# A change to a kernel

A Trainium2 kernel in Tile for eight cores. Each change is traced through the code before it is run; then its result is given, and at the end why.

## The inputs

From the reference program:

~~~python
D_MODEL = 1024
BATCH = 1
SEQ = 1024
DEPTH = 1
MIX_WIDTH = D_MODEL
ATT_WIDTH = MIX_WIDTH // 2
GMLP_WIDTH = MIX_WIDTH - ATT_WIDTH
ATT_HEAD_DIM = 64
N_ATT_HEADS = ATT_WIDTH // ATT_HEAD_DIM
N_GMLP_GROUPS = 8
GMLP_GROUP_DIM = GMLP_WIDTH // N_GMLP_GROUPS
CHUNK = 128
Q_BLOCK = 128
D_FF = 2816
CONV_WIDTH = 3
EPS = 1e-6
Q_END = ATT_WIDTH
K_END = 2 * ATT_WIDTH
V_END = 3 * ATT_WIDTH
U_END = V_END + GMLP_WIDTH
G_END = U_END + GMLP_WIDTH
IN_COLS = G_END + N_ATT_HEADS
kernel_name = "fox_gmlp_convffn_hybrid"
_drawn_inputs = setup_float32
def setup_float32(seed: int = 0) -> dict:
    key = jax.random.key(0)
    ks = jax.random.split(key, 16)
    f32 = jnp.float32
    x = jax.random.normal(ks[0], (BATCH, SEQ, D_MODEL), f32)
    norm_mix_g = 1.0 + 0.02 * jax.random.normal(ks[1], (DEPTH, D_MODEL), f32)
    w_in = jax.random.normal(ks[2], (DEPTH, D_MODEL, IN_COLS), f32) * D_MODEL ** -0.5
    b_forget = 2.0 + 0.5 * jax.random.normal(ks[3], (DEPTH, N_ATT_HEADS), f32)
    gmlp_norm_g = 1.0 + 0.02 * jax.random.normal(ks[4], (DEPTH, GMLP_WIDTH), f32)
    w_spatial = jax.random.normal(ks[5], (DEPTH, N_GMLP_GROUPS, CHUNK, CHUNK), f32) * CHUNK ** -0.5
    b_spatial = 1.0 + 0.1 * jax.random.normal(ks[6], (DEPTH, N_GMLP_GROUPS, CHUNK), f32)
    w_out = jax.random.normal(ks[7], (DEPTH, MIX_WIDTH, D_MODEL), f32) * MIX_WIDTH ** -0.5
    norm_ffn_g = 1.0 + 0.02 * jax.random.normal(ks[8], (DEPTH, D_MODEL), f32)
    w_up = jax.random.normal(ks[9], (DEPTH, D_MODEL, 2 * D_FF), f32) * D_MODEL ** -0.5
    conv_w = jax.random.normal(ks[10], (DEPTH, CONV_WIDTH, 2 * D_FF), f32) * CONV_WIDTH ** -0.5
    conv_b = 0.01 * jax.random.normal(ks[11], (DEPTH, 2 * D_FF), f32)
    w_down = jax.random.normal(ks[12], (DEPTH, D_FF, D_MODEL), f32) * D_FF ** -0.5
    norm_final_g = 1.0 + 0.02 * jax.random.normal(ks[13], (D_MODEL,), f32)
    return {"x": x, "norm_mix_g": norm_mix_g, "w_in": w_in, "b_forget": b_forget,
            "gmlp_norm_g": gmlp_norm_g, "w_spatial": w_spatial, "b_spatial": b_spatial,
            "w_out": w_out, "norm_ffn_g": norm_ffn_g, "w_up": w_up, "conv_w": conv_w,
            "conv_b": conv_b, "w_down": w_down, "norm_final_g": norm_final_g}
def setup_float32(seed=0):
    import zlib
    import numpy as np
    out = dict(_drawn_inputs(seed))
    spreads = {}
    factors = {'norm_mix_g': 3.543,
     'gmlp_norm_g': 8.0,
     'norm_ffn_g': 4.552,
     'conv_b': 22.153,
     'norm_final_g': 7.537}
    for name, (base, spread) in spreads.items():
        noise = np.random.default_rng([zlib.crc32(name.encode()), seed]).standard_normal(out[name].shape)
        drawn = base * np.exp(spread * noise) if base else spread * noise
        out[name] = __import__('jax').numpy.asarray(drawn.astype(out[name].dtype))
    for name, factor in factors.items():
        out[name] = (out[name] * factor).astype(out[name].dtype)
    return out
def setup_inputs():
    return {k: jnp.asarray(v).astype(jnp.bfloat16) for k, v in setup_float32(0).items()}
~~~

## The kernel

This version passes the check below. Parts that the changes do not touch are left out, as marked.

~~~python
import concourse.bass as bass
from concourse import mybir
from concourse.libnrt import PhysicalAddress
from concourse.replica_groups import get_dma_mask_from_physical, logical_to_physical_core_id
from concourse.kernels.custom_comms.mesh import tile_mesh_allgather_device, tile_mesh_alltoall_device
AF = mybir.ActivationFunctionType
ALU = mybir.AluOpType
AX = mybir.AxisListType
BF = mybir.dt.bfloat16
F32 = mybir.dt.float32
G8 = [list(range(8))]
EPS = 1e-6
NEG = -1.0e30
def input_shard_spec():
    eight = ("core_a", "core_b", "hbm")
    return {
        "w_spatial": (None, eight, None, None),
        "b_spatial": (None, eight, None),
        "gmlp_norm_g": (None, eight),
        "b_forget": (None, eight),
    }
def kernel(tc, ins, outs):
# ... lines 23 to 29 left out
    E = mybir.EngineType
    with tc.sbuf_pool(name="sb", bufs=1) as sb, tc.sbuf_pool(name="wk", bufs=2) as wk, tc.psum_pool(
        name="pp", bufs=8
    ) as pp, tc.manual_schedule(engines={E.PE, E.Activation, E.DVE, E.SP}):
        TAGS = {"ps": 4, "nat": 3, "po": 1}
        def ps(dt=F32, shape=(128, 512), tag="ps"):
            return pp.tile(list(shape), dt, tag=tag, name=tag, bufs=TAGS[tag])
        identf = sb.tile([128, 128], F32, name="identf")
        ident = sb.tile([128, 128], BF, name="ident")
        triu = sb.tile([128, 128], F32, name="triu")
        onesf = sb.tile([128, 128], F32, name="onesf")
        onesb = sb.tile([1, 128], BF, name="onesb")
        maskq = sb.tile([128, 128], BF, name="maskq")
        pairs = sb.tile([128, 128], F32, name="pairs")
        quads = sb.tile([128, 128], F32, name="quads")
        epst = sb.tile([128, 1], F32, name="epst")
        mhalf = sb.tile([128, 64], F32, name="mhalf")
        zb = sb.tile([128, 512], BF, name="zb")
        w_in_sb = sb.tile([128, 8, 321], BF, name="w_in_sb", tag="early0")
        w_out_sb = sb.tile([128, 8, 1024], BF, name="w_out_sb")
        w_up_sb = sb.tile([128, 8, 768], BF, name="w_up_sb")
        w_dn_sb = [sb.tile([128, 3, 1024], BF, name=f"wd{r}") for r in range(6)] + [None, None]
        xt = sb.tile([128, 4, 1024], BF, name="xt", tag="early1")
        xrp = sb.tile([128, 512], BF, name="xrp")
        xr = [sb.tile([128, 512], BF, name=f"xr{h}") for h in range(2)]
        rows = sb.tile([8, 128], BF, name="rows")
        rows2 = sb.tile([9, 128], BF, name="rows2")
        prow = sb.tile([1, 1024 + 65], BF, name="prow")
        cw = sb.tile([4, 768], BF, name="cw")
        wsp = sb.tile([128, 128], BF, name="wsp")
        gate = sb.tile([1, 8], BF, name="gate")
        gatef = sb.tile([1, 1], F32, name="gatef")
# ... lines 62 to 78 left out
        def constants():
            nc.gpsimd.affine_select(out=maskq[:], in_=zb[:, 0:128], compare_op=ALU.is_ge, fill=NEG, base=0,
                                    pattern=[[-1, 128]], channel_multiplier=1)
            nc.gpsimd.affine_select(out=triu[:], in_=onesf[:], compare_op=ALU.is_ge, fill=0.0, base=0,
                                    pattern=[[1, 128]], channel_multiplier=-1)
            for m, n in ((pairs, 64), (quads, 32)):
                for a in range(0, 128, n):
                    nc.gpsimd.tensor_copy(m[a:a + n, :].rearrange("p (b f) -> p b f", f=n),
                                          identf[a:a + n, a:a + n].unsqueeze(1).to_broadcast([n, 128 // n, n]))
        def load_xrp():
            for c in range(2):
                nc.sync.dma_start(out=xrp[c * 64:(c + 1) * 64, :],
                                  in_=x[bass.ds(pid * 64 + 512, 64), c * 512:(c + 1) * 512])
        def load_xr(h):
            v = x[bass.ds(pid * 64 + h * 512, 64), :].rearrange("(q p) (c n) -> c p q n", q=2, c=4)
            for c in range(4):
                nc.sync.dma_start(out=xr[h][c * 32:(c + 1) * 32, :].rearrange("p (q n) -> p q n", q=2), in_=v[c])
        w_in_v = w_in.rearrange("(t p) c -> p t c", p=128)
        def load_w_in():
            nc.sync.dma_start(out=w_in_sb[:, :, 320:321], in_=w_in_v[:, :, bass.ds(pid + 2560, 1)])
            for dst, src in ((128, 1536), (192, 2048), (256, 1024), (0, 0), (64, 512)):
                if dst == 192:
                    load_xrp()
                nc.sync.dma_start(out=w_in_sb[:, :, dst:dst + 64], in_=w_in_v[:, :, bass.ds(pid * 64 + src, 64)])
        nc.gpsimd.dma_start(out=prow[:, 0:64], in_=ins["gmlp_norm_g"][:, :])
        nc.gpsimd.dma_start(out=prow[:, 64:65], in_=ins["b_forget"][:, :])
        def late_loads():
            nc.gpsimd.dma_start(out=wsp[:], in_=ins["w_spatial"][0, 0])
            nc.gpsimd.dma_start(out=prow[:, 65:65 + 1024], in_=ins["norm_final_g"][:].unsqueeze(0))
        def load_rows2():
            nc.sync.dma_start(out=rows2[0:8, :], in_=ins["norm_ffn_g"][0].rearrange("(t p) -> t p", p=128))
            nc.sync.dma_start(out=rows2[8:9, :], in_=ins["b_spatial"][0])
        def load_cw():
            for a in range(2):
                nc.sync.dma_start(out=cw[0:3, a * 384:(a + 1) * 384],
                                  in_=ins["conv_w"][0][:, bass.ds(ff0 + a * 2816, 384)])
                nc.sync.dma_start(out=cw[3:4, a * 384:(a + 1) * 384],
                                  in_=ins["conv_b"][0:1, bass.ds(ff0 + a * 2816, 384)])
        def load_w_out(r0, r1):
            for r in range(r0, r1, 4):
                for a in range(2):
                    w_o = w_out[a * 512 + r * 64:a * 512 + r * 64 + 256, :].rearrange("(r p) n -> p r n", p=64)
                    nc.sync.dma_start(out=w_out_sb[a * 64:(a + 1) * 64, r:r + 4], in_=w_o)
        def load_w_up(a):
            w_up_v = w_up.rearrange("(t p) c -> p t c", p=128)
            nc.sync.dma_start(out=w_up_sb[:, :, a * 384:(a + 1) * 384],
                              in_=w_up_v[:, :, bass.ds(ff0 + a * 2816, 384)])
        def load_w_dn(r0, r1):
            for r in range(r0, r1):
                if r >= 6:
                    w_dn_sb[r] = sb.tile([128, 3, 1024], BF, name=f"wd{r}", tag=f"early{r - 6}")
                if r < 7:
                    nc.sync.dma_start(out=w_dn_sb[r][:, 0:2, :],
                                      in_=w_down[r * 384:r * 384 + 256, :].rearrange("(t p) n -> p t n", p=128))
                    nc.sync.dma_start(out=w_dn_sb[r][:, 2, :], in_=w_down[r * 384 + 256:r * 384 + 384, :])
                else:
                    nc.sync.dma_start(out=w_dn_sb[r][:, 2, :], in_=w_down[2688:2816, :])
        def hold(i, ap):
            nc.sync.dma_start(out=gate[:, i:i + 1], in_=ap)
        par = sb.tile([128, 17], F32, name="par")
        bc65 = sb.tile([128, 65], F32, name="bc65")
        wsT = sb.tile([128, 128], BF, name="wsT")
        def params0():
            p0 = ps()
            nc.tensor.matmul(p0[:, 0:8], lhsT=rows[:], rhs=ident[0:8, 0:8], start=True, stop=True)
            nc.vector.tensor_copy(par[:, 0:8], p0[:, 0:8])
        def params1():
            p1 = ps()
            nc.tensor.matmul(p1[:, 0:65], lhsT=onesb[:], rhs=prow[:, 0:65], start=True, stop=True)
            nc.tensor.matmul(p1[:, 65:74], lhsT=rows2[:], rhs=ident[0:9, 0:9], start=True, stop=True)
            nc.vector.tensor_copy(par[:, 8:17], p1[:, 65:74])
            nc.vector.tensor_scalar(bc65[:, 0:64], p1[:, 0:64], 8.0, None, ALU.mult)
            nc.vector.tensor_copy(bc65[:, 64:65], p1[:, 64:65])
            p2 = ps(BF, (128, 1024))
            nc.tensor.transpose(p2[:, 0:128], wsp[:], ident[:])
            nc.vector.tensor_tensor(wsT[:], p2[:, 0:128], triu[:], ALU.mult)
        qa = sb.tile([66, 1024], BF, name="qa")
        ka = sb.tile([66, 1024], BF, name="ka")
        vaug = sb.tile([128, 8, 65], BF, name="vaug")
        uv = sb.tile([128, 8, 128], BF, name="uv")
        z = sb.tile([128, 8], F32, name="z")
        nlf = sb.tile([128, 8], F32, name="nlf")
        pref = sb.tile([128, 9], F32, name="pref")
        chl = sb.tile([128, 8, 2], BF, name="chl")
        mixN = [sb.tile([128, 4, 128], BF, name=f"mixN{h}") for h in range(2)]
        mixT = [sb.tile([128, 512], BF, name=f"mixT{h}") for h in range(2)]
        mixr = [sb.tile([128, 8, 64], BF, name=f"mixr{h}") for h in range(2)]
        h2 = [sb.tile([128, 512], F32, name=f"h2_{h}") for h in range(2)]
        hs0 = sb.tile([128, 512], BF, name="hs0")
        hs = [sb.tile([128, 512], BF, name=f"hsend{h}") for h in range(2)]
        xT = [sb.tile([128, 8, 512], BF, name=f"xT{h}", tag=f"xT{h}") for h in range(2)]
        rsr = [sb.tile([128, 8, 64], F32, name=f"rsr{h}") for h in range(2)]
        hr = [sb.tile([128, 8, 512], BF, name=f"hrecv{h}") for h in range(2)]
        hc = sb.tile([128, 6, 2 + 1024], BF, name="hc")
        acts = [sb.tile([128, 3, 512], BF, name=f"acts{h}") for h in range(2)]
        actr = [sb.tile([128, 8, 3, 64], BF, name=f"actr{h}") for h in range(2)]
        osend = [sb.tile([128, 2, 256], BF, name=f"os{h}") for h in range(2)]
        gfinq = sb.tile([128, 256], BF, name="gfinq")
        cwT = sb.tile([128, 6, 4], F32, name="cwT")
        def fills():
            nc.vector.memset(pref[:, 0:1], 0.0)
            nc.gpsimd.memset(qa[64:66, :], 1.0)
            nc.gpsimd.memset(vaug[:, :, 64:65], 1.0)
            nc.gpsimd.memset(hc[:, :, 0:2], 0.0)
        def rstd(dst, ms):
            nc.scalar.activation(dst, ms, AF.Ln, bias=epst[:])
            nc.scalar.activation(dst, dst, AF.Exp, scale=-0.5)
        def rstd_pool(dst, ms, dim=1):
            nc.vector.tensor_scalar(dst, ms, EPS * dim, None, ALU.add)
            nc.gpsimd.tensor_tensor(dst, dst, mhalf[:, 0:dst.shape[-1]], ALU.pow)
        def mean_sq(src, s1):
            junk = wk.tile([128, 512], BF, name="junk2", tag="junk2")
            nc.scalar.activation(junk[:, 0:src.shape[-1]], src, AF.Square, scale=1.0 / 32, accum_out=s1)
        def row_rstd(s1, pr, act=True):
            p = ps(tag="nat")
            nc.tensor.matmul(p[:, 0:1], lhsT=pr[:], rhs=s1[:], start=True, stop=True)
            s3 = wk.tile([128, 1], F32, name="s3", tag="s3")
            if act:
                rstd(s3[:], p[:, 0:1])
            else:
                rstd_pool(s3[:], p[:, 0:1])
            return s3
        nts = {}
        def nt_hn(key, src, s3):
            nts[key] = wk.tile([128, 512], BF, name="hn", tag="hn")
            nc.vector.tensor_scalar(nts[key][:], src, s3[:], None, ALU.mult)
        def nt_tr(key):
            tp = ps(BF, (128, 4, 2, 64), "nat")
            for d in range(4):
                nc.tensor.transpose(tp[:, d], nts[key][:, d * 128:(d + 1) * 128], ident[:])
            nts[key] = tp
        def nt_ev(key, gain, dst):
            nc.vector.tensor_tensor(dst.rearrange("p (c d f) -> p d c f", c=2, d=4), nts[key][:],
                                    gain.rearrange("p (c d) -> p d c", c=2).unsqueeze(3).to_broadcast(
                                        [128, 4, 2, 64]), ALU.mult)
        def gather(dst, src):
            tile_mesh_allgather_device(tc, dst, src, "R p f -> S p R f", replica_groups=G8)
        xs = {}
        def x_sq(t):
            junk = wk.tile([128, 1024], BF, name="junk4", tag="ptT", bufs=3)
            s1 = wk.tile([128, 1], F32, name="s1x", tag="s1x", bufs=4)
            s3 = wk.tile([128, 1], F32, name="s3x", tag="s3x", bufs=4)
            nc.scalar.activation(junk[:], xt[:, t, :], AF.Square, scale=1.0 / 32, accum_out=s1[:])
            if t == 1:
                rstd_pool(s3[:], s1[:])
            else:
                rstd(s3[:], s1[:])
            xs[t] = s3
        def x_hn(t):
            hn = wk.tile([128, 1024], BF, name="hn4", tag="pt", bufs=3)
            nc.vector.tensor_scalar(hn[:], xt[:, t, :], xs[t][:], None, ALU.mult)
            xs[t] = hn
        def x_tr(t):
            tp = ps(BF, (128, 8, 128))
            for k in range(8):
                nc.tensor.transpose(tp[:, k], xs[t][:, k * 128:(k + 1) * 128], ident[:])
            xs[t] = tp
        def x_ev(t):
            nc.vector.tensor_tensor(xT[0][:, :, t * 128:(t + 1) * 128], xs[t][:],
                                    par[:, 0:8].unsqueeze(2).to_broadcast([128, 8, 128]), ALU.mult)
        def stage0_send(h):
            nt_ev("x", par[:, 0:8], hs0[:])
            tile_mesh_allgather_device(tc, xT[h][:].rearrange("p k (r f) -> p k r f", r=8),
                                       hs0[:].rearrange("p (k f) -> p k f", k=8), "R p k f -> S p k R f",
                                       replica_groups=G8)
        def warm(n, src, tag="ps"):
            p = ps(tag=tag)
            for i in range(n):
                nc.tensor.matmul(p[:], lhsT=zb[:, 0:128], rhs=src, start=(i == 0), stop=(i == n - 1))
        pns = {}
        def nat(h, t, k0=0, k1=8):
            if t % 2 == 0 and k0 == 0:
                pns[h, t // 2] = ps(F32, (128, 2, 193), "nat")
            pn = pns[h, t // 2]
            for kt in range(k0, k1):
                nc.tensor.matmul(pn[:, t % 2, :], lhsT=xT[h][:, kt, t * 128:(t + 1) * 128],
                                 rhs=w_in_sb[:, kt, 128:321], start=(kt == 0), stop=(kt == 7))
        def zadd(h, tt):
            T = 4 * h + 2 * tt
            nc.vector.tensor_scalar(z[:, T:T + 2], pns[h, tt][:, :, 192], bc65[:, 64:65], None, ALU.add)
        def vcopy(h, tts=range(2)):
            for tt in tts:
                T = 4 * h + 2 * tt
                nc.vector.tensor_copy(vaug[:, T:T + 2, 0:64], pns[h, tt][:, :, 128:192])
        def gelu(h, tt):
            T = 4 * h + 2 * tt
            nc.scalar.activation(uv[:, T:T + 2, :], pns[h, tt][:, :, 0:128], AF.Gelu_apprx_tanh)
        def qk(h, k0, k1):
            if k0 == 0:
                pns[h, "q"] = ps()
            for kt in range(k0, k1):
                nc.tensor.matmul(pns[h, "q"][:], lhsT=w_in_sb[:, kt, 0:128], rhs=xT[h][:, kt, :],
                                 start=(kt == 0), stop=(kt == 7))
        def qk_out(h, i):
            cols = slice(h * 512, h * 512 + 512)
            pq = pns[h, "q"]
            if i == 0:
                nc.scalar.mul(qa[0:64, cols], pq[0:64, :], 0.125)
            else:
                nc.scalar.copy(ka[0:64, cols], pq[64:128, :])
        def forget1(h):
            t4 = slice(4 * h, 4 * h + 4)
            ab = wk.tile([128, 4], F32, name="ab", tag="ab")
            ex = wk.tile([128, 4], F32, name="ex", tag="ex")
            ln = wk.tile([128, 4], F32, name="ln", tag="ln")
            mn = wk.tile([128, 4], F32, name="mn", tag="mn")
            nc.vector.tensor_scalar(mn[:], z[:, t4], 0.0, None, ALU.min)
            nc.vector.scalar_tensor_tensor(ab[:], mn[:], 2.0, z[:, t4], ALU.mult, ALU.subtract)
            nc.scalar.activation(ex[:], ab[:], AF.Exp)
            nc.scalar.activation(ln[:], ex[:], AF.Ln, bias=1.0)
            pns[h, "f"] = (ln, mn)
        def forget2(h):
            t4 = slice(4 * h, 4 * h + 4)
            ln, mn = pns[h, "f"]
            nc.vector.tensor_tensor(nlf[:, t4], ln[:], mn[:], ALU.subtract)
            nc.vector.tensor_tensor_scan(pref[:, 4 * h + 1:4 * h + 5], onesf[:, 0:4], nlf[:, t4],
                                         pref[:, 4 * h:4 * h + 1], ALU.mult, ALU.add)
        def forget3(h):
            t4 = slice(4 * h, 4 * h + 4)
            pc = ps()
            nc.tensor.matmul(pc[:, 0:4], lhsT=triu[:], rhs=nlf[:, t4], start=True, stop=False)
            nc.tensor.matmul(pc[:, 0:4], lhsT=onesf[:], rhs=pref[:, t4], start=False, stop=True)
            nc.vector.tensor_copy(chl[:, t4, 0], pc[:, 0:4])
            nc.vector.tensor_tensor(chl[:, t4, 1], pc[:, 0:4], chl[:, t4, 0], ALU.subtract)
        def crow_mm(h):
            pr = ps()
            for t in range(4):
                nc.tensor.matmul(pr[64:66, t * 128:(t + 1) * 128], lhsT=chl[:, 4 * h + t, :], rhs=ident[:],
                                 start=True, stop=True)
            pns[h, "c"] = pr
        def crow_out(h):
            nc.vector.tensor_copy(ka[64:66, h * 512:h * 512 + 512], pns[h, "c"][64:66, :])
        vns = [None, None]
        def gmlp1a_v(h):
            t4 = slice(4 * h, 4 * h + 4)
            sq = wk.tile([128, 4, 64], F32, name="sq", tag="sq")
            nc.gpsimd.tensor_tensor(sq[:], uv[:, t4, 64:128], uv[:, t4, 64:128], ALU.mult)
            sg_ss = wk.tile([128, 4], F32, name="sg_ss", tag="sg_ss")
            nc.vector.reduce_sum(sg_ss[:], sq[:], axis=AX.X)
            pns[h, "ss"] = sg_ss
            vg = wk.tile([128, 4, 64], F32, name="vg", tag="vg")
            nc.gpsimd.tensor_tensor(vg[:], uv[:, t4, 64:128], bc65[:, 0:64].unsqueeze(1).to_broadcast([128, 4, 64]),
                                    ALU.mult)
            pns[h, "vg"] = vg
        def gmlp1a_s(h):
            rs = wk.tile([128, 4], F32, name="sg_rs", tag="sg_rs")
            rstd_pool(rs[:], pns[h, "ss"][:], 64)
            pns[h, "rs"] = rs
        def gmlp1b(h):
            vns[h] = wk.tile([128, 4, 64], BF, name="vn", tag="vn")
            nc.gpsimd.tensor_tensor(vns[h][:], pns[h, "vg"][:],
                                    pns[h, "rs"][:].unsqueeze(2).to_broadcast([128, 4, 64]), ALU.mult)
        def gmlp2(h):
            t4 = slice(4 * h, 4 * h + 4)
            pm = ps(F32, (128, 4, 64), "nat")
            nc.tensor.matmul(pm[:], lhsT=wsT[:], rhs=vns[h][:], start=True, stop=True)
            nc.vector.scalar_tensor_tensor(mixN[h][:, :, 64:128], pm[:], par[:, 16:17], uv[:, t4, 0:64], ALU.add,
                                           ALU.mult)
        pts, ptTs, pos = {}, {}, [None, None]
        def att_s(h, i):
            T = 4 * h + i
            parts = []
            for c in range(h + 1):
                w = 512 if c < h else (i + 1) * 128
                p = ps()
                nc.tensor.matmul(p[:, 0:w], lhsT=qa[:, T * 128:T * 128 + 128], rhs=ka[:, c * 512:c * 512 + w],
                                 start=True, stop=(c < h))
                if c == h:
                    nc.tensor.matmul(p[:, w - 128:w], lhsT=ident[:], rhs=maskq[:], start=False, stop=True)
                parts.append((p, c, w))
            pts[h, i] = parts
        def att_m(h, i, part=None):
            if part in (None, 0):
                pts[h, i, "m"] = wk.tile([128, 2], F32, name="mx", tag="mx", bufs=4)
            mx = pts[h, i, "m"]
            for p, c, w in pts[h, i]:
                if part in (None, c):
                    nc.vector.reduce_max(mx[:, c:c + 1], p[:, 0:w], axis=AX.X, negate=True)
            if h and part in (None, 1):
                nc.vector.tensor_tensor(mx[:, 0:1], mx[:, 0:1], mx[:, 1:2], ALU.min)
        def att_e(h, i):
            pt = wk.tile([128, 1024], BF, name="pt", tag="pt", bufs=3)
            for p, c, w in pts[h, i]:
                nc.scalar.activation(pt[:, c * 512:c * 512 + w], p[:, 0:w], AF.Exp, bias=pts[h, i, "m"][:, 0:1])
            pts[h, i] = pt
        def att_t(h, i):
            n = 4 * h + i + 1
            tp = ps(BF, (128, 1024), "nat" if h else "ps")
            for j in range(n):
                nc.tensor.transpose(tp[:, j * 128:(j + 1) * 128], pts[h, i][:, j * 128:(j + 1) * 128], ident[:])
            pts[h, i] = tp
        def att_c(h, i):
            n = 4 * h + i + 1
            pT = wk.tile([128, 1024], BF, name="ptT", tag="ptT", bufs=3)
            if h and i < 1:
                nc.scalar.copy(pT[:, 0:n * 128], pts[h, i][:, 0:n * 128])
            else:
                nc.vector.tensor_copy(pT[:, 0:n * 128], pts[h, i][:, 0:n * 128])
            ptTs[h, i] = pT
        def att_v(h, i):
            n = 4 * h + i + 1
            if i == 0:
                pos[h] = ps(F32, (128, 4, 65), "po")
            if h and i == 3:
                pos[h] = pos[h], ps(F32, (128, 4, 65), "nat")
            p = pos[h][1] if h and i == 3 else pos[h]
            for j in range(n):
                nc.tensor.matmul(p[:, i, :], lhsT=ptTs[h, i][:, j * 128:(j + 1) * 128], rhs=vaug[:, j, :],
                                 start=(j == 0), stop=(j == n - 1))
        def finish_att(h, t0=0, t1=4):
            p = pos[h] if not isinstance(pos[h], tuple) else pos[h][1 if t0 == 3 else 0]
            rec = wk.tile([128, 4], F32, name="rec", tag="rec")
            nc.vector.reciprocal(rec[:, t0:t1], p[:, t0:t1, 64])
            nc.vector.tensor_tensor(mixN[h][:, t0:t1, 0:64], p[:, t0:t1, 0:64],
                                    rec[:, t0:t1].unsqueeze(2).to_broadcast([128, t1 - t0, 64]), ALU.mult)
        def finish_mix(h, t0=0, t1=4):
            tp = ps(BF, (128, 4, 128))
            for t in range(t0, t1):
                nc.tensor.transpose(tp[:, t, :], mixN[h][:, t, :], ident[:])
            nc.vector.tensor_copy(mixT[h][:].rearrange("p (a b) -> p a b", a=4)[:, t0:t1], tp[:, t0:t1])
        def exchange1(h):
            tile_mesh_alltoall_device(tc, mixr[h][:], mixT[h][:].rearrange("p (s f) -> p s f", s=8),
                                      "R p S f -> S p R f", replica_groups=G8)
        sent = {}
        hns = {}
        s1s, s3s = [None, None], [None, None]
        def stage3_p(h, q):
            return s1s[h][q][:, 0:256] if h else s1s[h][0][:, q * 256:(q + 1) * 256]
        def stage3_x(h):
            s1s[h] = [ps() for _ in range(1 + h)]
            for i, p in enumerate(s1s[h]):
                n = 512 // (1 + h)
                nc.tensor.matmul(p[:, 0:n], lhsT=ident[:], rhs=xr[h][:, i * n:(i + 1) * n], start=True, stop=False)
        def stage3_mm(h, q, r0=0, r1=8):
            for r in range(r0, r1):
                for c in range(4):
                    nc.tensor.matmul(stage3_p(h, q)[c * 32:(c + 1) * 32, :],
                                     lhsT=mixr[h][:, r, q * 32:(q + 1) * 32],
                                     rhs=w_out_sb[:, r, c * 256:(c + 1) * 256], start=False,
                                     stop=(r == 7 and (h == 1 or q == 1)), tile_position=(0, c * 32))
        def stage3_hn(h, q=None):
            if q is None:
                hns[h] = wk.tile([128, 512], BF, name="hn", tag="hn")
                nc.vector.tensor_copy(hns[h][:], s1s[h][0][:])
            else:
                if q == 0:
                    hns[h] = wk.tile([128, 512], BF, name="hn", tag="hn")
                nc.vector.tensor_copy(hns[h][:, q * 256:(q + 1) * 256], stage3_p(h, q))
        def stage3_sq(h):
            s3s[h] = wk.tile([128, 2], F32, name="s12", tag="s12")
            for q in range(2):
                mean_sq(hns[h][:, q * 256:(q + 1) * 256], s3s[h][:, q:q + 1])
        def stage3_h2(h):
            n = 512 // (1 + h)
            for i, p in enumerate(s1s[h]):
                nc.scalar.copy(h2[h][:, i * n:(i + 1) * n], p[:, 0:n])
        def stage3_tr(h, q):
            tp = ps(BF, (128, 2, 4, 32), "nat")
            for j in range(2):
                nc.tensor.transpose(tp[:, j], hns[h][:, q * 256 + j * 128:q * 256 + j * 128 + 128], ident[:])
            nts[h, q] = tp
        def stage3_ev(h, q):
            g = par[:, 8:16].rearrange("p (c j) -> p j c", c=4).unsqueeze(3).to_broadcast([128, 2, 4, 32])
            nc.vector.tensor_tensor(hs[h][:, q * 256:(q + 1) * 256].rearrange("p (j c r) -> p j c r", j=2, c=4),
                                    nts[h, q][:], g, ALU.mult)
        def stage3_rs(h):
            p = ps(tag="nat")
            if h == 0:
                sp = wk.tile([128, 2, 32], F32, name="sp", tag="sp")
                nc.vector.tensor_tensor(sp[:], quads[:, 0:32].unsqueeze(1).to_broadcast([128, 2, 32]),
                                        s3s[h][:].unsqueeze(2).to_broadcast([128, 2, 32]), ALU.mult)
                nc.tensor.matmul(p[:, 0:64], lhsT=onesf[:], rhs=sp[:], start=True, stop=True)
                rsb = p
            else:
                nc.tensor.matmul(p[:, 0:2], lhsT=quads[:], rhs=s3s[h][:], start=True, stop=True)
                rsb = wk.tile([128, 2], F32, name="s32", tag="s32")
                rstd_pool(rsb[:], p[:, 0:2])
            s3s[h] = rsb
        def stage3_rs1(h):
            rsb = wk.tile([128, 64], F32, name="rsb", tag="rsb")
            rstd(rsb[:], s3s[h][:, 0:64])
            s3s[h] = rsb
        def stage3_rs2(h):
            sp = wk.tile([128, 2, 32], F32, name="sp", tag="sp")
            nc.vector.tensor_tensor(sp[0:32], quads[0:32, 0:32].unsqueeze(1).to_broadcast([32, 2, 32]),
                                    s3s[h][0:32].unsqueeze(2).to_broadcast([32, 2, 32]), ALU.mult)
            p = ps(tag="nat")
            nc.tensor.matmul(p[:, 0:64], lhsT=onesf[0:32, :], rhs=sp[0:32], start=True, stop=True)
            rsb = wk.tile([128, 64], F32, name="rsb", tag="rsb")
            nc.vector.tensor_copy(rsb[:], p[:, 0:64])
            s3s[h] = rsb
        def stage3_send(cc, h):
            sent[h] = cc.remote_dma_broadcast_einops(hr[h][:], hs[h][:], remote_sem=cc.sems[0],
                                                             repeat="R p f -> S p R f")
        def stage3_send2(cc, h):
            i1 = cc.remote_dma_broadcast_einops(rsr[h][:], s3s[h][:], remote_sem=cc.sems[1],
                                                repeat="R p f -> S p R f")
            cc.wait_inc(cc.sems[0], sent[h], acquire=[hr[h][:]])
            cc.wait_inc(cc.sems[1], i1, acquire=[rsr[h][:]])
        def conv_params():
            pw = ps()
            for ct in range(6):
                nc.tensor.matmul(pw[:, ct * 4:ct * 4 + 4], lhsT=cw[:, ct * 128:ct * 128 + 128], rhs=ident[0:4, 0:4],
                                 start=True, stop=True)
            nc.vector.tensor_copy(cwT[:].rearrange("p a b -> p (a b)"), pw[:, 0:24])
        def gain_params():
            pg = ps()
            for c in range(4):
                nc.tensor.matmul(pg[c * 32:(c + 1) * 32, 0:256], lhsT=onesb[:, 0:32],
                                 rhs=prow[:, 65 + c * 256:65 + (c + 1) * 256], start=True, stop=True)
            nc.scalar.copy(gfinq[:], pg[:, 0:256])
        ys = {}
        ups = {}
        def up_mm(h, ft, a, k0=0, k1=8):
            c0 = a * 384 + ft * 128
            if k0 == 0:
                ups[h, ft, a] = ps()
            for kt in range(k0, k1):
                nc.tensor.matmul(ups[h, ft, a][:], lhsT=w_up_sb[:, kt, c0:c0 + 128],
                                 rhs=hr[h][:].rearrange("p R (q j c r) -> p c j R q r", q=2, j=2, c=4)[:, kt // 2, kt % 2],
                                 start=(kt == 0), stop=(kt == 7))
        def up_hc(h, ft, a):
            b = 2 + h * 512
            nc.vector.tensor_tensor(hc[:, a * 3 + ft, b:b + 512], ups[h, ft, a][:],
                                    rsr[h][:].rearrange("p r f -> p (r f)"), ALU.mult)
        def up_y0(h, ft, a):
            b = 2 + h * 512
            ct = a * 3 + ft
            y0 = wk.tile([128, 512], BF, name="y0", tag="y0")
            y1 = wk.tile([128, 512], BF, name="y1", tag="y1")
            nc.scalar.activation(y0[:], hc[:, ct, b:b + 512], AF.Identity, scale=cwT[:, ct, 2:3],
                                 bias=cwT[:, ct, 3:4])
            nc.scalar.mul(y1[:], hc[:, ct, b - 1:b + 511], cwT[:, ct, 1:2])
            ys[h, ft, a] = y0, y1
        def up_y12(h, ft, a):
            b = 2 + h * 512
            ct = a * 3 + ft
            y0, y1 = ys[h, ft, a]
            y2 = wk.tile([128, 512], BF, name="y2", tag="y2")
            nc.vector.tensor_scalar(y2[:], hc[:, ct, b - 2:b + 510], cwT[:, ct, 0:1], None, ALU.mult)
            nc.vector.tensor_tensor(y0[:], y0[:], y1[:], ALU.add)
            nc.vector.tensor_tensor(y2[:], y2[:], y0[:], ALU.add)
            ys[h, ft, a] = y2
        early = [(a, k) for a in (1, 0) for k in range(8)]
        def fill(n):
            for a, k in early[:n]:
                up_mm(0, 0, a, k, k + 1)
            del early[:n]
        def up_a(h, ft, a):
            up_mm(h, ft, a)
            up_hc(h, ft, a)
            up_y0(h, ft, a)
        def glu_s(h, ft):
            sl = wk.tile([128, 512], BF, name="sl", tag="sl")
            nc.scalar.activation(sl[:], ys[h, ft, 1][:], AF.Silu)
            ys[h, ft, 1] = sl
        def glu_m(h, ft):
            nc.vector.tensor_tensor(acts[h][:, ft, :], ys[h, ft, 1][:], ys[h, ft, 0][:], ALU.mult)
        def exchange3(h):
            tile_mesh_alltoall_device(tc, actr[h][:], acts[h][:].rearrange("p t (s f) -> p t s f", s=8),
                                      "R p t S f -> S p R t f", replica_groups=G8)
        fin = {}
        def stage5(key, rs=range(8), ts=(0, 1, 2)):
            h, q = key
            if key not in fin:
                fin[key] = ps()
            p = fin[key]
            for r in rs:
                for t in ts:
                    if r == 7 and t < 2:
                        continue
                    for c in range(4):
                        nc.tensor.matmul(p[c * 32:(c + 1) * 32, 0:256], lhsT=actr[h][:, r, t, q * 32:q * 32 + 32],
                                         rhs=w_dn_sb[r][:, t, c * 256:(c + 1) * 256], start=(r == 0 and t == 0),
                                         stop=(r == 7 and t == 2), tile_position=(0, c * 32))
        def stage5_sq(key):
            h, q = key
            h3 = wk.tile([128, 256], F32, name="h3", tag="pt", bufs=3)
            s1 = wk.tile([128, 1], F32, name="s1", tag="s1")
            nc.vector.tensor_tensor(h3[:], fin[key][:, 0:256], h2[h][:, q * 256:(q + 1) * 256], ALU.add)
            mean_sq(h3[:], s1[:])
            fin[key] = (h3, s1)
        def stage5_out(key):
            h, q = key
            h3, s1 = fin[key]
            s3 = row_rstd(s1, quads, h == 1)
            nc.vector.scalar_tensor_tensor(osend[h][:, q, :], h3[:], s3[:], gfinq[:], ALU.mult, ALU.mult)
        arrive = [xT[h][:].rearrange("p r (q n) -> q p r n", q=2) for h in range(2)]
        def send_root(cc, keys):
# ... lines 568 to 579 left out
        def store(key):
            h, q = key
            o = out[h * 512:(h + 1) * 512, :].rearrange("(r q p) (c n) -> q c p r n", q=2, p=32, c=4)[q]
            for c in range(4):
                nc.sync.dma_start(
                    out=o[c], in_=arrive[h][q][c * 32:(c + 1) * 32])
        warm(8, zb[:])
        x_sq(0)
        x_hn(0)
        params0()
        x_tr(0)
        warm(3, zb[:])
        x_sq(1)
        constants()
        late_loads()
        fills()
        load_w_in()
        load_rows2()
        x_sq(2)
        x_ev(0)
        x_hn(1)
        x_tr(1)
        warm(1, zb[:])
        x_sq(3)
        x_hn(2)
        x_tr(2)
        x_ev(1)
        warm(2, zb[:])
        xr1s = wk.tile([128, 1], F32, name="s1", tag="s1")
        mean_sq(xrp[:], xr1s[:])
        x_hn(3)
        x_ev(2)
        nat(0, 0)
        x_tr(3)
        xr1s = row_rstd(xr1s, pairs)
        nc.scalar.preload_act_table_set("gelu_apprx_tanh_and_others")
        nat(0, 1)
        x_ev(3)
        nt_hn("x", xrp[:], xr1s)
        params1()
        nat(0, 2)
        nat(0, 3)
        nt_tr("x")
        gelu(0, 0)
        gelu(0, 1)
        nc.scalar.preload_act_table_set("natural_log_exp_and_others")
        zadd(0, 0)
        zadd(0, 1)
        forget1(0)
        stage0_send(1)
        load_cw()
        load_w_out(0, 4)
        load_xr(0)
        load_xr(1)
        hold(0, hs0[0:1, 0:1])
        load_w_out(4, 8)
        load_w_up(1)
        qk(0, 0, 6)
        forget2(0)
        forget3(0)
        vcopy(0)
        qk(0, 6, 8)
        crow_mm(0)
        qk_out(0, 0)
        qk_out(0, 1)
        crow_out(0)
        conv_params()
        warm(1, zb[:])
        att_s(0, 0)
        att_s(0, 1)
        att_m(0, 0)
        att_e(0, 0)
        att_s(0, 2)
        att_m(0, 1)
        att_e(0, 1)
        att_s(0, 3)
        nat(1, 0)
        att_m(0, 2)
        att_e(0, 2)
        att_m(0, 3)
        att_e(0, 3)
        nat(1, 1)
        gmlp1a_v(0)
        gmlp1a_s(0)
        gmlp1b(0)
        att_t(0, 0)
        att_c(0, 0)
        att_t(0, 1)
        att_c(0, 1)
        nat(1, 2, 0, 4)
        att_v(0, 0)
        att_t(0, 2)
        att_c(0, 2)
        nat(1, 2, 4, 8)
        att_v(0, 1)
        att_t(0, 3)
        att_c(0, 3)
        zadd(1, 0)
        att_v(0, 2)
        nat(1, 3, 0, 4)
        att_v(0, 3)
        gmlp2(0)
        nat(1, 3, 4, 8)
        finish_att(0)
        zadd(1, 1)
        forget1(1)
        qk(1, 0, 2)
        finish_mix(0)
        exchange1(0)
        hold(2, mixT[0][0:1, 0:1])
        hold(1, mixT[0][0:1, 0:1])
        load_w_up(0)
        load_w_dn(0, 1)
        qk(1, 2, 6)
        forget2(1)
        forget3(1)
        nc.scalar.preload_act_table_set("gelu_apprx_tanh_and_others")
        qk(1, 6, 8)
        stage3_x(0)
        stage3_mm(0, 0, 0, 2)
        crow_mm(1)
        qk_out(1, 0)
        qk_out(1, 1)
        crow_out(1)
        gelu(1, 0)
        gelu(1, 1)
        nc.scalar.preload_act_table_set("natural_log_exp_and_others")
        stage3_mm(0, 0, 2, 8)
        stage3_mm(0, 1)
        with tc.collective(replica_groups=G8, shared_outs=[hr[0][:], rsr[0][:]], sems=2) as cc:
            vcopy(1)
            att_s(1, 0)
            stage3_hn(0)
            warm(1, zb[:], "po")
            stage3_tr(0, 0)
            stage3_tr(0, 1)
            att_s(1, 1)
            warm(4, zb[:], "po")
            att_m(1, 0, 0)
            stage3_h2(0)
            stage3_sq(0)
            stage3_ev(0, 0)
            stage3_ev(0, 1)
            stage3_send(cc, 0)
            att_m(1, 0, 1)
            att_e(1, 0)
            att_m(1, 1)
            att_s(1, 2)
            stage3_rs(0)
            att_e(1, 1)
            stage3_rs1(0)
            stage3_send2(cc, 0)
        att_m(1, 2)
        gmlp1a_v(1)
        gmlp1a_s(1)
        gmlp1b(1)
        att_t(1, 0)
        warm(2, zb[:], "po")
        att_c(1, 0)
        att_s(1, 3)
        warm(1, zb[:], "po")
        att_e(1, 2)
        att_m(1, 3)
        att_t(1, 1)
        att_c(1, 1)
        att_e(1, 3)
        nc.scalar.preload_act_table_set("silu_and_others")
        att_v(1, 0)
        att_t(1, 2)
        fill(2)
        att_c(1, 2)
        gmlp2(1)
        att_v(1, 1)
        fill(1)
        att_t(1, 3)
        att_v(1, 2)
        att_c(1, 3)
        finish_att(1, 0, 3)
        fill(4)
        att_v(1, 3)
        finish_mix(1, 0, 3)
        finish_att(1, 3, 4)
# ... lines 762 to 824 left out
            def act_send(i, t0, t1):
                return cc.remote_dma_broadcast_einops(
                    actr[1][:, :, t0:t1, :], acts[1][:, t0:t1, :].rearrange("p t (s f) -> p t s f", s=8),
                    remote_sem=cc.sems[i], rearrange="R p t S f -> S p R t f")
# ... lines 829 to 877 left out
~~~

## The check

Each version is built for the chip and then run in the instruction-level simulator with its race detector on. The run must end, and the outputs must be finite and agree with the reference within bounds. A version can fail by a data race, a semaphore race, a deadlock, NaN or inf, wrong values, a read of memory that it has not written, or a refusal by the build. The simulator fills memory that was never written with NaN and refuses most reads of bytes that still belong to an earlier tile. Tile gives a tile its slot at its first write; tiles of one tag take their slots in the order in which the code first writes them, while other ready work may be reordered; a deadlock over slots is found when the kernel is built.

## Change 1, to the kernel above

~~~diff
--- before.py
+++ after.py
@@ -137,7 +137,8 @@
             nc.sync.dma_start(out=gate[:, i:i + 1], in_=ap)
         par = sb.tile([128, 17], F32, name="par")
         bc65 = sb.tile([128, 65], F32, name="bc65")
-        wsT = sb.tile([128, 128], BF, name="wsT")
+        wsT = sb.tile([128, 2, 128], BF, name="wsT")
+        bsp = sb.tile([128, 2], F32, name="bsp")
         def params0():
             p0 = ps()
             nc.tensor.matmul(p0[:, 0:8], lhsT=rows[:], rhs=ident[0:8, 0:8], start=True, stop=True)
@@ -151,7 +152,10 @@
             nc.vector.tensor_copy(bc65[:, 64:65], p1[:, 64:65])
             p2 = ps(BF, (128, 1024))
             nc.tensor.transpose(p2[:, 0:128], wsp[:], ident[:])
-            nc.vector.tensor_tensor(wsT[:], p2[:, 0:128], triu[:], ALU.mult)
+            nc.vector.tensor_tensor(wsT[:, 1], p2[:, 0:128], triu[:], ALU.mult)
+            nc.vector.tensor_scalar(wsT[:, 0], wsT[:, 1], 0.5, None, ALU.mult)
+            nc.vector.tensor_scalar(bsp[:, 0:1], par[:, 16:17], 0.5, None, ALU.mult)
+            nc.vector.tensor_copy(bsp[:, 1:2], par[:, 16:17])
         qa = sb.tile([66, 1024], BF, name="qa")
         ka = sb.tile([66, 1024], BF, name="ka")
         vaug = sb.tile([128, 8, 65], BF, name="vaug")
@@ -225,7 +229,7 @@
                 rstd(s3[:], s1[:])
             xs[t] = s3
         def x_hn(t):
-            hn = wk.tile([128, 1024], BF, name="hn4", tag="pt", bufs=3)
+            hn = wk.tile([128, 1024], BF, name="hn4", tag="pt", bufs=4)
             nc.vector.tensor_scalar(hn[:], xt[:, t, :], xs[t][:], None, ALU.mult)
             xs[t] = hn
         def x_tr(t):
@@ -260,6 +264,21 @@
             for tt in tts:
                 T = 4 * h + 2 * tt
                 nc.vector.tensor_copy(vaug[:, T:T + 2, 0:64], pns[h, tt][:, :, 128:192])
+        def gelu_s(h, tt):
+            px = pns[h, tt][:, :, 0:128]
+            g = wk.tile([128, 2, 128], F32, name="ge", tag="y0")
+            nc.scalar.activation(g[:], px, AF.Square, scale=0.044715 ** 0.5)
+            pns[h, tt, "g"] = g
+        def gelu_i(h, tt):
+            g = pns[h, tt, "g"]
+            nc.vector.scalar_tensor_tensor(g[:], g[:], 1.0, pns[h, tt][:, :, 0:128], ALU.add, ALU.mult)
+        def gelu_t(h, tt):
+            g = pns[h, tt, "g"]
+            nc.scalar.activation(g[:], g[:], AF.Tanh, scale=0.7978845608028654)
+        def gelu_d(h, tt):
+            T = 4 * h + 2 * tt
+            nc.vector.scalar_tensor_tensor(uv[:, T:T + 2, :], pns[h, tt, "g"][:], 1.0, pns[h, tt][:, :, 0:128],
+                                           ALU.add, ALU.mult)
         def gelu(h, tt):
             T = 4 * h + 2 * tt
             nc.scalar.activation(uv[:, T:T + 2, :], pns[h, tt][:, :, 0:128], AF.Gelu_apprx_tanh)
@@ -311,18 +330,18 @@
         vns = [None, None]
         def gmlp1a_v(h):
             t4 = slice(4 * h, 4 * h + 4)
-            sq = wk.tile([128, 4, 64], F32, name="sq", tag="sq")
+            sq = wk.tile([128, 4, 64], F32, name="sq", tag="sl")
             nc.gpsimd.tensor_tensor(sq[:], uv[:, t4, 64:128], uv[:, t4, 64:128], ALU.mult)
             sg_ss = wk.tile([128, 4], F32, name="sg_ss", tag="sg_ss")
             nc.vector.reduce_sum(sg_ss[:], sq[:], axis=AX.X)
             pns[h, "ss"] = sg_ss
-            vg = wk.tile([128, 4, 64], F32, name="vg", tag="vg")
+            vg = wk.tile([128, 4, 64], F32, name="vg", tag="y1")
             nc.gpsimd.tensor_tensor(vg[:], uv[:, t4, 64:128], bc65[:, 0:64].unsqueeze(1).to_broadcast([128, 4, 64]),
                                     ALU.mult)
             pns[h, "vg"] = vg
         def gmlp1a_s(h):
             rs = wk.tile([128, 4], F32, name="sg_rs", tag="sg_rs")
-            rstd_pool(rs[:], pns[h, "ss"][:], 64)
+            rstd_pool(rs[:], pns[h, "ss"][:], 64 if h else 256)
             pns[h, "rs"] = rs
         def gmlp1b(h):
             vns[h] = wk.tile([128, 4, 64], BF, name="vn", tag="vn")
@@ -331,8 +350,8 @@
         def gmlp2(h):
             t4 = slice(4 * h, 4 * h + 4)
             pm = ps(F32, (128, 4, 64), "nat")
-            nc.tensor.matmul(pm[:], lhsT=wsT[:], rhs=vns[h][:], start=True, stop=True)
-            nc.vector.scalar_tensor_tensor(mixN[h][:, :, 64:128], pm[:], par[:, 16:17], uv[:, t4, 0:64], ALU.add,
+            nc.tensor.matmul(pm[:], lhsT=wsT[:, h], rhs=vns[h][:], start=True, stop=True)
+            nc.vector.scalar_tensor_tensor(mixN[h][:, :, 64:128], pm[:], bsp[:, h:h + 1], uv[:, t4, 0:64], ALU.add,
                                            ALU.mult)
         pts, ptTs, pos = {}, {}, [None, None]
         def att_s(h, i):
@@ -357,7 +376,7 @@
             if h and part in (None, 1):
                 nc.vector.tensor_tensor(mx[:, 0:1], mx[:, 0:1], mx[:, 1:2], ALU.min)
         def att_e(h, i):
-            pt = wk.tile([128, 1024], BF, name="pt", tag="pt", bufs=3)
+            pt = wk.tile([128, 1024], BF, name="pt", tag="pt", bufs=4)
             for p, c, w in pts[h, i]:
                 nc.scalar.activation(pt[:, c * 512:c * 512 + w], p[:, 0:w], AF.Exp, bias=pts[h, i, "m"][:, 0:1])
             pts[h, i] = pt
@@ -377,7 +396,7 @@
             ptTs[h, i] = pT
         def att_v(h, i):
             n = 4 * h + i + 1
-            if i == 0:
+            if pos[h] is None:
                 pos[h] = ps(F32, (128, 4, 65), "po")
             if h and i == 3:
                 pos[h] = pos[h], ps(F32, (128, 4, 65), "nat")
@@ -553,7 +572,7 @@
                                          stop=(r == 7 and t == 2), tile_position=(0, c * 32))
         def stage5_sq(key):
             h, q = key
-            h3 = wk.tile([128, 256], F32, name="h3", tag="pt", bufs=3)
+            h3 = wk.tile([128, 256], F32, name="h3", tag="pt", bufs=4)
             s1 = wk.tile([128, 1], F32, name="s1", tag="s1")
             nc.vector.tensor_tensor(h3[:], fin[key][:, 0:256], h2[h][:, q * 256:(q + 1) * 256], ALU.add)
             mean_sq(h3[:], s1[:])
@@ -611,21 +630,19 @@
         x_ev(2)
         nat(0, 0)
         x_tr(3)
+        nat(0, 1)
         xr1s = row_rstd(xr1s, pairs)
-        nc.scalar.preload_act_table_set("gelu_apprx_tanh_and_others")
-        nat(0, 1)
         x_ev(3)
         nt_hn("x", xrp[:], xr1s)
-        params1()
         nat(0, 2)
+        zadd(0, 0)
+        gelu_s(0, 0)
         nat(0, 3)
         nt_tr("x")
-        gelu(0, 0)
-        gelu(0, 1)
-        nc.scalar.preload_act_table_set("natural_log_exp_and_others")
-        zadd(0, 0)
         zadd(0, 1)
+        gelu_s(0, 1)
         forget1(0)
+        nc.scalar.preload_act_table_set("exp_and_others")
         stage0_send(1)
         load_cw()
         load_w_out(0, 4)
@@ -636,61 +653,68 @@
         load_w_up(1)
         qk(0, 0, 6)
         forget2(0)
+        gelu_i(0, 0)
+        gelu_i(0, 1)
         forget3(0)
-        vcopy(0)
         qk(0, 6, 8)
         crow_mm(0)
         qk_out(0, 0)
         qk_out(0, 1)
+        gelu_t(0, 0)
+        gelu_t(0, 1)
         crow_out(0)
-        conv_params()
-        warm(1, zb[:])
+        params1()
+        gelu_d(0, 0)
+        warm(2, zb[:], "po")
+        att_s(0, 3)
+        att_s(0, 2)
+        att_s(0, 1)
+        att_m(0, 3)
+        att_e(0, 3)
+        gelu_d(0, 1)
         att_s(0, 0)
-        att_s(0, 1)
+        att_m(0, 2)
+        att_e(0, 2)
+        nat(1, 0)
+        att_m(0, 1)
+        att_e(0, 1)
+        att_t(0, 3)
+        att_c(0, 3)
         att_m(0, 0)
         att_e(0, 0)
-        att_s(0, 2)
-        att_m(0, 1)
-        att_e(0, 1)
-        att_s(0, 3)
-        nat(1, 0)
-        att_m(0, 2)
-        att_e(0, 2)
-        att_m(0, 3)
-        att_e(0, 3)
-        nat(1, 1)
+        nc.scalar.preload_act_table_set("natural_log_exp_and_others")
         gmlp1a_v(0)
         gmlp1a_s(0)
+        vcopy(0)
         gmlp1b(0)
+        nat(1, 1, 0, 4)
+        att_t(0, 2)
+        att_c(0, 2)
+        att_v(0, 3)
+        nat(1, 1, 4, 8)
+        att_t(0, 1)
+        att_c(0, 1)
+        att_v(0, 2)
         att_t(0, 0)
         att_c(0, 0)
-        att_t(0, 1)
-        att_c(0, 1)
-        nat(1, 2, 0, 4)
+        att_v(0, 1)
+        nat(1, 2, 0, 2)
+        zadd(1, 0)
         att_v(0, 0)
-        att_t(0, 2)
-        att_c(0, 2)
-        nat(1, 2, 4, 8)
-        att_v(0, 1)
-        att_t(0, 3)
-        att_c(0, 3)
-        zadd(1, 0)
-        att_v(0, 2)
-        nat(1, 3, 0, 4)
-        att_v(0, 3)
         gmlp2(0)
-        nat(1, 3, 4, 8)
         finish_att(0)
-        zadd(1, 1)
-        forget1(1)
-        qk(1, 0, 2)
+        nat(1, 2, 2, 8)
         finish_mix(0)
         exchange1(0)
         hold(2, mixT[0][0:1, 0:1])
         hold(1, mixT[0][0:1, 0:1])
         load_w_up(0)
         load_w_dn(0, 1)
-        qk(1, 2, 6)
+        conv_params()
+        nat(1, 3)
+        zadd(1, 1)
+        forget1(1)
+        qk(1, 0, 6)
         forget2(1)
         forget3(1)
         nc.scalar.preload_act_table_set("gelu_apprx_tanh_and_others")
~~~

### Trace

1. Hunks in order.
   - `wsT` becomes [128, 2, 128]; `bsp` [128, 2] is new.
   - `params1` writes both halves of `wsT` and both columns of `bsp`.
   - Tag "pt" goes from 3 to 4 slots in `x_hn`, `att_e` and `stage5_sq`.
   - New `gelu_s/gelu_i/gelu_t/gelu_d` use tag "y0" (F32 [128, 2, 128]) and the PSUM tiles `pns[h, tt]`.
   - `sq` moves to tag "sl" and `vg` to tag "y1".
   - `rstd_pool` takes dim 256 for h = 0.
   - `gmlp2` reads `wsT[:, h]` and `bsp[:, h:h + 1]`.
   - `att_v` allocates `pos[h]` on `pos[h] is None`.
   - The schedule of half 0 is reordered: `params1()` moves from after `nt_hn` to after `crow_out(0)`; `zadd(0, ·)` moves earlier; attention runs tiles 3, 2, 1, 0; `conv_params`, `vcopy(0)` and the `nat(1, ·)` calls move.

2. Arithmetic of the doubled GELU. `gelu_s` gives 0.044715·x², since the scale is its square root applied before the square. `gelu_i` gives (that + 1)·x, `gelu_t` gives tanh(0.79788·that), and `gelu_d` gives (tanh + 1)·x, which is twice the tanh-approximate GELU. So u and v in `uv[:, 0:4]` are doubled. Does the norm undo it? With dim 256, (4S + 256·EPS)^-0.5 is half of (S + 64·EPS)^-0.5, times 2v: equal to the earlier value. In `gmlp2(0)`, `wsT[:, 0]` and `bsp[:, 0:1]` carry 0.5 and u carries 2. Half 1 uses plain `gelu(1, ·)`, dim 64 and column 1. The values agree.

3. Operands. `gelu_i` and `gelu_d` each have one SBUF tensor and one PSUM tensor. The Trainium skill's PSUM page limits a VectorE instruction to one PSUM tensor input, which these keep. `gelu_s` reads PSUM on ScalarE, which is allowed. The GpSimd operations in `gmlp1a_v` still touch SBUF only.

4. Tag sizes. "ge" is 256 F32 = 1024 bytes per partition; `y0` is 512 BF = 1024 bytes. `sq` and `vg` are also 1024 bytes, equal to `sl` and `y1`. "pt" grows by one 2048-byte slot; dropping tags "sq" and "vg" returns 2 × 2 × 1024 = 4096 bytes. `wsT` adds 256 bytes and `bsp` a few. The total does not grow by this count, so space closes.

5. Slots of "y0": `ge` for tt = 0 and tt = 1 take its two slots; both are last read by `gelu_d`, long before the first `up_y0`. No third tile is wanted in between.

6. PSUM tag "nat", 3 slots. First writes run: pns[0,0], the `row_rstd` tile, pns[0,1], then `nt_tr("x")`. The fourth needs the `row_rstd` tile back, which `rstd` frees on ScalarE. pns[0,0] and pns[0,1] now stay until `gelu_d` and `vcopy(0)`. `nat(1, 0)` takes the slot that `nt_ev` in `stage0_send(1)` frees. `nat(1, 2, 0, 2)` wants another; `vcopy(0)` stands earlier in the text, and needs nothing of that matmul. `gmlp2(0)` takes the third. No cycle.

7. Tag "ps", 4 slots. After `params1` (p1, p2, freed by DVE) come `att_s(0,3)`, `(0,2)`, `(0,1)`, `(0,0)`. Each score tile is freed by its `att_e`. `att_t(0, 3)` needs one slot, freed by `att_e(0, 3)`, which stands before it and needs only `att_m(0, 3)`. `att_s(0, 0)` can be the fourth live tile. No cycle shows.

8. `att_v`: the first trip is now i = 3 with h = 0, where `pos[0] is None` allocates; i = 2, 1, 0 reuse it. For h = 1, i = 0 allocates and i = 3 makes the tuple as before. Each i closes its own start/stop group before the next starts, and columns are disjoint, so clearing the bank's bits at each start loses nothing. `vaug` is written by `vcopy(0)` before `att_v(0, 3)` in the text. Closed.

9. Table sets. `forget1(0)` does Exp and Ln before `preload_act_table_set("exp_and_others")`. Then Tanh and Exp follow, and the skill's ScalarE page lists tanh in that set. `natural_log_exp_and_others` is back before the next Ln in `forget1(1)`. Closed.

10. Moved reads of what `params1` writes. It writes `par[:, 8:17]`, `bc65[:, 0:64]`, `bc65[:, 64:65]`, `wsT` and `bsp`. Readers: `gmlp1a_v(0)` reads `bc65[:, 0:64]` after the new place; `gmlp2(0)` reads `wsT` and `bsp` after it; `stage3_ev` reads `par[:, 8:16]` after it. Does any reader stand before it? `zadd` is unchanged: `nc.vector.tensor_scalar(z[:, T:T + 2], pns[h, tt][:, :, 192], bc65[:, 64:65], None, ALU.add)`. `zadd(0, 0)` now follows `nat(0, 2)`, and `zadd(0, 1)` follows `nt_tr("x")`; `params1()` comes only after `crow_out(0)`.

11. Could something else write `bc65[:, 64:65]` first? The tile is created by `bc65 = sb.tile([128, 65], F32, name="bc65")`, after left-out lines 62 to 78, so those cannot write it. The b_forget DMA fills `prow[:, 64:65]`, another tile. `fills` writes `pref`, `qa`, `vaug` and `hc`. The only printed writer is `nc.vector.tensor_copy(bc65[:, 64:65], p1[:, 64:65])` in `params1`.

12. Could scheduling put the write first? DVE is in `manual_schedule`, and both accesses are VectorE instructions. Tile's tracking sees the read first and the write later, so the recorded edge is write-after-read and keeps the wrong order. Downstream also blocks it: `crow_out(0)` needs `chl`, from `nlf`, from `forget1(0)`, from `z`, from `zadd`, all ahead of `params1`. The read hits 128 × 1 never-written F32 values on every schedule; left alone, NaN would run through `z` into `nlf` and `chl`.

13. Weighing. The slots, tags, table sets and doubled arithmetic hold. The moved `params1()` leaves `zadd(0, 0)` reading an unwritten bias column, certain and met early. The forecast is a read of memory never written, with NaN as its less likely first report.

Verdict before the run: it reads memory that it has not written, or goes out of bounds (chance of passing: 3 in 100).

### Result

The version read memory that it had not written, or went out of bounds.

~~~text
concourse.bass_interp.WorkerFailure: Worker process crashed during simulation: 1 (exit code 1), 2 (exit code 1), 3 (exit code 1), 4 (exit code 1), 5 (exit code 1), 6 (exit code 1), 7 (exit code 1), 8 (exit code 1)
Worker 1 raised RuntimeError: Attempt to read data for sbuf tensor bc65_157 (id: 38) accessed memory that's uninitialized
(The other workers' errors are in this exception's `raised`, and on stderr.)
~~~

## Trying a fix

Steps 10 to 12 found this fault: worker 1's unwritten `bc65_157` is the tile whose column 64 `zadd(0, 0)` reads before `params1()`. A repair must write that column first; splitting it off lets `params1()` keep its new place.

~~~diff
--- before.py
+++ after.py
@@ -144,11 +144,14 @@
             nc.tensor.matmul(p0[:, 0:8], lhsT=rows[:], rhs=ident[0:8, 0:8], start=True, stop=True)
             nc.vector.tensor_copy(par[:, 0:8], p0[:, 0:8])
+        def params_b():
+            pb = ps()
+            nc.tensor.matmul(pb[:, 0:1], lhsT=onesb[:], rhs=prow[:, 64:65], start=True, stop=True)
+            nc.vector.tensor_copy(bc65[:, 64:65], pb[:, 0:1])
         def params1():
             p1 = ps()
-            nc.tensor.matmul(p1[:, 0:65], lhsT=onesb[:], rhs=prow[:, 0:65], start=True, stop=True)
+            nc.tensor.matmul(p1[:, 0:64], lhsT=onesb[:], rhs=prow[:, 0:64], start=True, stop=True)
             nc.tensor.matmul(p1[:, 65:74], lhsT=rows2[:], rhs=ident[0:9, 0:9], start=True, stop=True)
             nc.vector.tensor_copy(par[:, 8:17], p1[:, 65:74])
             nc.vector.tensor_scalar(bc65[:, 0:64], p1[:, 0:64], 8.0, None, ALU.mult)
-            nc.vector.tensor_copy(bc65[:, 64:65], p1[:, 64:65])
             p2 = ps(BF, (128, 1024))
             nc.tensor.transpose(p2[:, 0:128], wsp[:], ident[:])
@@ -635,4 +638,5 @@
         x_ev(3)
         nt_hn("x", xrp[:], xr1s)
+        params_b()
         nat(0, 2)
         zadd(0, 0)
~~~

`params_b()` writes the bias column before both `zadd(0, ·)` calls, from `prow[:, 64:65]`, whose DMA is issued earlier. It adds one tile of tag "ps", freed by one copy where the earlier version held two such tiles, so no slot cycle is expected. SBUF does not grow. The remaining risk is a second fault later in the reordered half 0, but its slots, operands and halved factors close when counted. Chance of passing: 88 in 100.

The patched version passed the check.

The run confirms that the forget bias is now written before both `zadd(0, ·)` calls and that the one extra "ps" tile closes no slot cycle; the patched version was not run on a chip. The patch cures the fault. It gives up the late place of the forget-bias write alone, at the price of that tile; the rest of `params1()` stays after `crow_out(0)`.

## Why change 1 failed

The rule comes from the code and the message: the bytes of a tile that a VectorE instruction reads must be written before that read, and Tile orders accesses to the same bytes as the code issues them, so it keeps a read that precedes its write.

In the kernel before the change, `params1()` stood before both `zadd` calls.

A chip would be harmed: `z` would take whatever the SBUF held instead of `b_forget`, and wrong forget gates would follow (not run).

The trace in hindsight. The forecast was right. Step 10 decided it by setting `zadd` against the moved `params1()`; step 11 ruled out other writers and step 12 another order.

Step 6 holds: `pns[0,0]` and `pns[0,1]` stay live until `vcopy(0)`, so `nt_tr("x")`, the fourth of the "nat" tiles, can only take the slot of the `row_rstd` tile. The patched version, with the same order of "nat" tiles, builds and passes.

Step 2 takes the exponent in `mhalf` to be -0.5, though the fill of `mhalf` is not printed; the pass of the patched version agrees with that. Step 11 excludes the left-out lines 62 to 78 by where `bc65` is created.

To carry over. When a change moves a setup helper that fills several tiles later in the schedule, list every tile and column it writes and find the first reader of each, including a single bias column used by an early step such as `zadd`.
